# A change to a kernel

A Trainium2 kernel in raw Bass. Each change is traced through the code before it is run; then its result is given, and at the end why.

## The inputs

From the reference program:

~~~python
D_MODEL = 1024
BATCH = 1
SEQ = 1024
DEPTH = 2
CHUNK = 64
N_META = 16
HEAD_DIM = 64
N_GROUPS = 4
GROUP_W = D_MODEL // N_GROUPS
MIX_W = N_GROUPS * GROUP_W
CONV_K = 3
SWA_HEADS = GROUP_W // HEAD_DIM
SWA_KV_HEADS = SWA_HEADS // 2
SWA_GQA = SWA_HEADS // SWA_KV_HEADS
SWA_WINDOW = 128
SWA_WIN_CHUNKS = SWA_WINDOW // CHUNK
ROPE_THETA = 500000.0
ROPE_DIMS = HEAD_DIM // 4
RET_HEADS = GROUP_W // HEAD_DIM
RET_THETA = 10000.0
RET_EPS = 1e-6
RWKV_HEADS = GROUP_W // HEAD_DIM
DECAY_LORA = 32
A_LORA = 32
V_LORA = 32
G_LORA = 64
RWKV_GN_EPS = 64e-5
D_FF = 256 * round(8 * D_MODEL / 3 / 256)
LN_EPS = 1e-5
ALPHA = (2 * DEPTH) ** 0.25
BETA = (8 * DEPTH) ** -0.25
CONV_P = 3 * GROUP_W
SWA_P = SWA_HEADS * HEAD_DIM + 2 * SWA_KV_HEADS * HEAD_DIM
RET_P = 4 * GROUP_W
RWKV_SIZES = (GROUP_W, GROUP_W, GROUP_W, DECAY_LORA, A_LORA, G_LORA)
RWKV_P = sum(RWKV_SIZES)
IN_SIZES = (CONV_P, SWA_P, RET_P, RWKV_P)
IN_P = sum(IN_SIZES)
~~~

The reference program's inputs, by name, type and shape:

~~~text
x: float32 [1, 1024, 1024]
meta_tokens: float32 [16, 1024]
ln_in_g: float32 [1024]
ln_in_b: float32 [1024]
w_in: float32 [2, 1024, 3200]
conv_w: float32 [2, 3, 256]
swa_sinks: float32 [2, 4]
rwkv_mu: float32 [2, 896]
rwkv_w0: float32 [2, 256]
rwkv_w_up: float32 [2, 32, 256]
rwkv_a0: float32 [2, 256]
rwkv_a_up: float32 [2, 32, 256]
rwkv_g_up: float32 [2, 64, 256]
rwkv_k_k: float32 [2, 256]
rwkv_k_a: float32 [2, 256]
rwkv_r_k: float32 [2, 4, 64]
rwkv_gn_w: float32 [2, 256]
rwkv_gn_b: float32 [2, 256]
rwkv_v0: float32 [1, 256]
rwkv_v_down: float32 [1, 256, 32]
rwkv_v_up: float32 [1, 32, 256]
w_out: float32 [2, 1024, 1024]
ln1_g: float32 [2, 1024]
ln1_b: float32 [2, 1024]
ffn_w_up: float32 [2, 1024, 5632]
ffn_conv_w: float32 [2, 3, 5632]
ffn_w_down: float32 [2, 2816, 1024]
ln2_g: float32 [2, 1024]
ln2_b: float32 [2, 1024]
~~~

## The kernel

This version passes the check below. Parts that the changes do not touch are left out, as marked.

~~~python
from contextlib import ExitStack
import concourse.bass as bass
import numpy as np
from concourse import mybir
F32 = mybir.dt.float32
ALU = mybir.AluOpType
ACT = mybir.ActivationFunctionType
AX = mybir.AxisListType
DEPTH, D, META, SEQ = 2, 1024, 16, 1024
TOK = META + SEQ
P = 128
KD = D // P
D_FF = 2816
KF = D_FF // P
NUP = 2 * KF
HD = 64
ALPHA = (2 * DEPTH) ** 0.25
LN_EPS, RET_EPS, GN_EPS = 1e-5, 1e-6, 64e-5
DECAY_SCALE = float(np.exp(-0.5))
NEG = -1e30
SLOTS = 5
CHUNKS = [(0, META + 2 * P)] + [(META + 2 * P * c, 2 * P) for c in range(1, 4)]
NCH = len(CHUNKS)
CW = CHUNKS[0][1]
NU = DEPTH * NCH
NT = 1 + SEQ // P
TILES = [(0, META)] + [(META + P * j, P) for j in range(SEQ // P)]
def layer_of(u):
    return u // NCH
def chunk_of(u):
    return CHUNKS[u % NCH]
def span_of(u, ph):
    t0, n = chunk_of(u)
    skip = (META if ph else META - 2) if u == NCH else 0
    return t0 + skip, n - skip
def width(u, name):
    if name[:3] == "out" or name[:2] == "up":
        return span_of(u, 0)[1]
    return span_of(u, 1)[1] if name[:2] == "dn" else chunk_of(u)[1]
def tiles_of(u):
    c = u % NCH
    if c == 0:
        return [(0, 0, META), (1, META, P), (2, META + P, P)]
    return [(2 * c + 1, 0, P), (2 * c + 2, P, P)]
def nth_tile(u, j):
    return layer_of(u) * NT + j
def tiles_before(u):
    return nth_tile(u, tiles_of(u)[0][0])
IN_TILES = ["lo", "r0", "r1", "k0", "k1", "v0", "v1", "cc0", "cx0", "cb0", "cc1", "cx1", "cb1",
            "rq0", "rq1", "rk0", "rk1", "rv0", "rv1", "rg0", "rg1", "sq0", "sq1", "sk", "sv"]
N_IN = len(IN_TILES)
UNIQUE = N_IN + KD + NUP + KF
MIX_PART = ["lo", "r0", "r1", "k0", "k1", "v0", "v1"]
RET_PART = ["rq0", "rq1", "rk0", "rk1", "rv0", "rv1", "rg0", "rg1"]
CONV_PART = ["cc0", "cx0", "cb0", "cc1", "cx1", "cb1"]
SWA_PART = ["sq0", "sq1", "sk", "sv"]
def input_part(u):
    if u == 0:
        return MIX_PART + RET_PART + SWA_PART + CONV_PART
    return MIX_PART + ([] if u == 1 else RET_PART) + CONV_PART + SWA_PART
def in_order(u):
    out = []
    for name in input_part(u):
        out.append(name)
    return out
SMALL_BANK = dict(lw0=2, la0=3, lw1=5, la1=6, lg0=4, lg1=7, ss0=2, ss1=3, lt=4, lv0=5, lv1=6, bo0=2, bo1=3)
def small_order(u):
    return [name for name in SMALL_BANK if layer_of(u) or name not in ("lt", "lv0", "lv1")]
def last_small(u):
    return "lv1" if layer_of(u) else "ss1"
def small_by_vector(name):
    return name[0] == "b"
SMALL_AT, SMALL_FREED, SMALL_PREV = {}, {}, {}
# ... lines 74 to 82 left out
RWKV_START, INPUT_START, SIDE_START, ATTENTION_START = 12, 14, 20, 31
def all_blocks():
    out = [(0, name) for name in in_order(0)] + [(1, name) for name in RET_PART]
    for u in range(NU - 1):
        out += [(u, f"out{m}") for m in range(KD)]
        out += [(u + 1, name) for name in in_order(u + 1)]
        out += [(u, f"up{f}") for f in range(NUP)]
        if u == NU - 2:
            out += [(u + 1, f"out{m}") for m in range(KD)]
        out += [(u, f"dn{m}") for m in range(KD)]
    out += [(NU - 1, f"up{f}") for f in range(NUP)]
    return out + [(NU - 1, f"dn{m}") for m in range(KD)]
def nth_norm(i):
    return {2 * NU - 3: 2 * NU - 2, 2 * NU - 2: 2 * NU - 3}.get(i, i)
WARM = 22
LAST_VAR = 12
DOWN_ENDS = {(KF * m + KF - 1) // KD: m for m in range(KD)}
BLOCKS = all_blocks()
AT = {key: i for i, key in enumerate(BLOCKS)}
assert len(AT) == len(BLOCKS)
def by_vector(name):
    return name[:3] == "out" or name[:2] == "dn"
MEAN_BANK, VAR_BANK = 5, 4
FREED = []
# ... lines 107 to 123 left out
USES = all_uses()
LEVELS = 5
def levels_of(j):
    return 3 if j == 0 else LEVELS
def groups_of(u):
    tiles = tiles_of(u)
    return [tiles[:1], tiles[1:]] if u % NCH == 0 else [tiles]
def nth_group(u, i):
    return layer_of(u) * (NCH + 1) + (u % NCH + 1 if u % NCH else i)
def levels_before(group):
    return sum(levels_of(0 if g % (NCH + 1) == 0 else 1) for g in range(group))
C_SIZES = dict(ident=128, eps=3, zero=2, first_end=0, ones=128, maskML=2 * HD, lvl=LEVELS * HD,
               m2=HD, m2T=HD, i64=HD, reset=CW, mean=128, dmask=512, qdec=256, kdec=256, kdecM=256, glen=4, swmask=208, swmask1=208)
C_AT = {}
for _c, _s in C_SIZES.items():
    C_AT[_c] = sum(C_SIZES[m] for m in C_AT)
NC_COLS = sum(C_SIZES.values())
P_SIZES = dict(mu=7, w0=2, a0=2, v0=2, k_k=2, k_a=2, r_k=2, gn_w=2, gn_b=2, conv=6, ffn=3 * NUP, sink=4,
               up=256, vdown=64, vup=256, ln1=2 * KD, ln2=2 * KD)
P_AT = {}
for _c, _s in P_SIZES.items():
    P_AT[_c] = sum(P_SIZES[m] for m in P_AT)
NP_COLS = sum(P_SIZES.values())
ROW = {name: i for i, name in enumerate(
    ["lo", "r0", "r1", "k0", "k1", "v0", "v1", "q0", "q1", "b0", "b1", "lg0", "lg1", "bo0", "bo1", "pr0", "pr1",
     "rq0", "rq1", "rk0", "rk1", "rv0", "rv1", "rg0", "rg1", "qd0", "qd1", "sq0", "sq1"])}
NROW = len(ROW)
MIXED = ["lo", "r0", "r1", "k0", "k1", "v0", "v1"]
TEMP = dict(d0=0, d1=1, p0=2, p1=3, sk=4, cc1=5, cx1=6, cb1=7, cc0=8, cx0=9, cb0=10, lv0=11, lv1=12, lt=13,
            m70=14, m71=15, m60=16, m61=17, s0=18, s1=19, la0=20, la1=21, tq0=18, tq1=19, tk=20)
KPAD = META + HD
WIN = KPAD + P
def alongside(main, *sides):
    for _ in main:
        for side in sides:
            next(side, None)
def together(main, *sides):
    alongside(main, *sides)
    rest(*sides)
def rest(*sides):
    live = list(sides)
    while live:
        live = [side for side in live if next(side, "ended") != "ended"]
def advance(program, steps):
    for _ in range(steps):
        next(program, None)
def chain(*programs):
    for program in programs:
        yield from program
def until_attention(u):
    for _ in range(ATTENTION_START - SIDE_START - 11 if u == 0 else 0):
        yield
def late(steps, program):
    for _ in range(steps):
        yield
    yield from program
def build(nc, x, meta, weights, params, ln_in, ln_rows, consts, tables, out):
    with ExitStack() as ctx:
        def sb(name, cols):
            return ctx.enter_context(nc.sbuf_tensor(name, [P, cols], F32))
# ... lines 184 to 203 left out
        YW = sb("YW", 768)
        SC = sb("SC", 4 * WIN)[:, :].rearrange("p (h s) -> p h s", h=4)
# ... lines 206 to 209 left out
        par = sb("par", DEPTH * NP_COLS)
        small = sb("small", 300)
        ln_in_sb = sb("ln_in_cols", 2 * KD)
        BK = wset[:, 0:1024].rearrange("p (i t m k) -> p i t m k", i=2, t=2, m=2)
        X = wset[:, 1024:2048].rearrange("p (i h k) -> p i h k", i=2, h=4)
        S1 = wset[:, 2048:3072].rearrange("p (i h m s) -> p i h m s", i=2, h=4, m=2)
        TT = wset[:, 3072:4096].rearrange("p (m i h s) -> p i h m s", i=2, h=4, m=2)
        Y1 = wset[:, 4096:4608]
        GT = wset[:, 4096:4352].rearrange("p (c t k) -> p c t k", c=2, t=2)
# ... lines 219 to 221 left out
        ET = wset[:, 5376:5632].rearrange("p (t s) -> p t s", t=2)
        ysq = wset[:, 0:768]
        PR = prpt[:, 0:4 * WIN].rearrange("p (h s) -> p h s", h=4)
        PT = prpt[:, 1024:2048].rearrange("p (m h s) -> p m h s", m=2, h=4)
# ... lines 226 to 229 left out
        def c(name, n=None):
            a = C_AT[name]
            return con[:, a:a + (n or C_SIZES[name])]
        def pc(u, name, i=0):
            a = layer_of(u) * NP_COLS + P_AT[name] + i
            return par[:, a:a + 1]
        def pcs(u, name):
            a = layer_of(u) * NP_COLS + P_AT[name]
            return par[:, a:a + P_SIZES[name]]
        def row(name, n, a=0):
            return rows[:, ROW[name], 2 + a:2 + a + n]
        def row2(name, n, a=0):
            return rows[:, ROW[name + "0"]:ROW[name + "0"] + 2, 2 + a:2 + a + n]
        def temp(name, n):
            return gT[:, TEMP[name], 0:n]
        def temp2(name, n):
            return gT[:, TEMP[name + "0"]:TEMP[name + "0"] + 2, 0:n]
        ident = c("ident")
        eps_ln, eps_ret, eps_gn = (con[:, C_AT["eps"] + i:C_AT["eps"] + i + 1] for i in range(3))
        psum = ctx.enter_context(nc.psum_tensor("psum", [P, 8, 512], F32))
        def bank(b):
            return psum[:, b, :]
        R0, R1, R2, R3, BX, BY = 2, 3, 4, 5, 6, 7
        at = [0]
        def small_cols(n):
            at[0] += n
            return small[:, at[0] - n:at[0]]
        bn3, mv3, sd3, rstd3 = ([small_cols(n) for _ in range(3)] for n in (12, 2, 1, 1))
        PCp = small_cols(36).rearrange("p (t c) -> p t c", t=2)
        ws1, ws2, ws3 = (small_cols(12) for _ in range(3))
        bn_end, mv_end = small_cols(96).rearrange("p (i s) -> p i s", i=2), small_cols(4).rearrange("p (i s) -> p i s", i=2)
        sd_end, rstd_end, warm = small_cols(2), small_cols(2), small_cols(1)
        mx, nm, rsum, es, den, rden, sk4 = (small_cols(4) for _ in range(7))
        def sem(name):
            return ctx.enter_context(nc.semaphore(name))
        S = {name: sem(name) for name in (
            "blk", "evA", "evV", "small", "smallA", "smallV", "down_k", "mixed", "halo7", "lo_act", "kx", "ksq", "rkp", "cum", "dexp",
            "conv", "vec", "r_turn", "a_turn", "k_turn", "r_rope", "r_qd", "a_rope", "fconv", "g_silu", "glu",
            "dm_sum", "n_mean", "n_mean_out", "n_var", "n_var_out", "ln_cent", "ln_sq", "ln_sqs", "ln_rstd", "ln_norm", "ln_hT",
            "w_tr", "w_trc", "w_s1", "w_s2", "w_mask1", "w_mask2", "w_t0", "w_unit", "w_pool", "w_y1", "w_y1m", "w_tt",
            "w_ttc", "w_lkv", "w_lkvc", "w_au", "w_auc", "w_get", "w_gt1", "w_gts", "w_ets", "w_fc", "w_z", "w_znew",
            "w_y", "w_yc", "w_cent", "w_sq", "w_ssq", "w_sd", "w_norm", "w_yT", "w_yTc", "w_mix",
            "r_tr", "r_kc", "r_vc", "r_sc", "r_sm", "r_state", "r_o", "r_oc", "r_ssq", "r_sd", "r_mix",
            "a_kept", "a_window", "a_vt", "a_vtc", "a_sc", "a_scm", "a_max", "a_exp", "a_es", "a_pn", "a_pt", "a_ptc",
            "a_oT", "a_mix",
            "in_first", "in_ident", "in_con", "in_par", "in_bn", "in_mv", "in_sd", "in_rstd", "in_norm", "in_T", "in_hT", "in_hT_v", "init",
            "tab_loaded", "end_rows", "end_tok", "end_stats", "end_mv", "end_sd", "end_cent", "end_tile", "end_T", "end_a", "end_v")}
        s_slot = [sem(f"slot{i}_loaded") for i in range(SLOTS)]
        s_x = [sem(f"in_x{j}") for j in range(NT)]
        s_out = [sem(f"out_done{i}") for i in range(2)]
        block = ctx.enter_context(nc.Block())
        def input_rows(j):
            if j == 0:
                return wset[:META, 0:D].rearrange("p (k d) -> p k d", k=KD)
            return hT[:, :, TILES[j][0]:TILES[j][0] + P]
        def load_input(j, eng):
            src = x[0, P * (j - 1):P * j, :] if j else meta
            eng.dma_start(input_rows(j), src.rearrange("s (k d) -> s k d", k=KD)).then_inc(s_x[j], 16)
        def later_inputs(u, input_tile):
            return [input_tile(j) for j, _, _ in tiles_of(u + 2)] if u + 2 < NCH else []
        def turned(a, b):
            return [(a[32 * g:32 * g + 32], b[32 * (g ^ 1):32 * (g ^ 1) + 32]) for g in range(4)]
        def freed_sem(i):
            return S["evV" if by_vector(BLOCKS[i][1]) else "evA"]
        def chunks_in(n):
            return [(cc, min(n, HD), slice(HD * cc, HD * cc + min(n, HD))) for cc in range(max(n // HD, 1))]
        def part(l, h):
            return (h // 2, h % 2) if l % 2 else (h % 2, h // 2)
        def exchanged(l, h):
            return 0 < l < LEVELS and part(l, h)[0] == 1
        def part_at(l, i, h):
            return HD * (2 * i + part(l, h)[1])
        def y1_at(ng, l, i, h):
            if ng == 2 and l:
                return 256 * part(l, h)[0] + part_at(l, i, h)
            return 256 * i + HD * h
        def znew_before(nth):
            return sum(1 if i % NT == 0 else 2 for i in range(nth))
        def end_bank(i, m):
            return bank(R0 + 2 * i + m // 4)[:, (m % 4) * P:(m % 4 + 1) * P]
        def last_tiles():
            return [(u, j, off) for u in range(NU - NCH, NU) for j, off, n in tiles_of(u) if j]
        @block.sync
        def _(sp):
            def turn_retention(u):
                n, r = chunk_of(u)[1], ROW["rq0"]
                sp.wait_ge(S["r_rope"], 4 * u)
                sp.wait_ge(S["evA"], FREED[AT[u, "rk1"]])
                for dst, src in turned(raw[:, 0:4, 0:n], rows[:, r:r + 4, 2:2 + n]):
                    sp.dma_start(dst, src).then_inc(S["r_turn"], 16)
            def turn_attention(u):
                n, r, t = chunk_of(u)[1], ROW["sq0"], TEMP["tq0"]
                sp.wait_ge(S["smallV"], SMALL_FREED[u, "bo1"])
                sp.wait_ge(S["evA"], FREED[AT[u, "sq1"]])
                for dst, src in turned(gT[:, t:t + 2, 0:n], rows[:, r:r + 2, 2:2 + n]):
                    sp.dma_start(dst, src).then_inc(S["a_turn"], 16)
            def turn_key(u):
                n = chunk_of(u)[1]
                sp.wait_ge(S["evA"], FREED[AT[u, "sk"]])
                for dst, src in turned(temp("tk", n), temp("sk", n)):
                    sp.dma_start(dst, src).then_inc(S["k_turn"], 16)
# ... lines 331 to 336 left out
            for i, (l, which, u, name, q) in enumerate(USES):
# ... lines 338 to 352 left out
                if i == 2:
                    sp.dma_start(con[:, first:], consts[:, first:]).then_inc(S["in_con"], 16)
                if name == ("rg1" if u == 1 else "lo"):
                    t0, n = chunk_of(u)
                    if u:
# ... lines 358 to 389 left out
            def store(u):
                for i, (uu, j, off) in enumerate(last_tiles()):
                    if uu == u:
                        if u == NU - 1:
                            g.wait_ge(S["end_tile"], j - NT + 3)
                        else:
                            g.wait_ge(S["end_a"], i + 1)
                            g.wait_ge(S["end_v"], i + 1)
                        g.dma_start(out[0, P * (j - 1):P * j, :], obuf[:, i % 2, :]).then_inc(s_out[i % 2], 16)
# ... lines 399 to 408 left out
        def _(a):
            act = a.activation
            def evac(u, name, dst, func=ACT.Copy, bias=None, parts=P):
                i, n = AT[u, name], width(u, name)
                a.wait_ge(S["blk"], i + 1)
                kw = {} if bias is None else dict(bias=bias[:parts])
                act(dst[:parts], psum[:parts, i % 2, :n], func, **kw).then_inc(S["evA"], 1)
            def input_tile(j):
                t0, n = TILES[j]
# ... lines 418 to 430 left out
            def ln_squares(i):
                t0, n = span_of(i // 2, i % 2)
                for m in range(KD):
                    a.wait_ge(S["ln_cent"], KD * nth_norm(i) + m + 1)
                    if m >= 3:
                        a.wait_ge(S["ln_sqs"], 7 * nth_norm(i) + max(m - 3, 1))
                    act(sqb[:, m % 3, :n], hT[:, m, t0:t0 + n], ACT.Square).then_inc(S["ln_sq"], 1)
                    yield
            def ln_root(i):
                n = span_of(i // 2, i % 2)[1]
                a.wait_ge(S["n_var"], nth_norm(i) + 1)
                act(rstdT[:, :n], bank(VAR_BANK)[:, :n], ACT.Sqrt, bias=eps_ln).then_inc(S["n_var_out"], 1)
            def ln_affine(i):
                u, ph = divmod(i, 2)
                t0, n = span_of(u, ph)
                gb = pcs(u, "ln2" if ph else "ln1")
                for m in range(KD):
                    a.wait_ge(S["ln_norm"], KD * nth_norm(i) + m + 1)
                    act(hT[:, m, t0:t0 + n], hT[:, m, t0:t0 + n], ACT.Identity, bias=gb[:, KD + m:KD + m + 1],
                        scale=gb[:, m:m + 1]).then_inc(S["ln_hT"], 1)
            def small(u, name, dst, func=ACT.Copy, bias=None, parts=P):
                n = chunk_of(u)[1]
                a.wait_ge(S["small"], SMALL_AT[u, name] + 1)
                kw = {} if bias is None else dict(bias=bias[:parts])
                act(dst[:parts], psum[:parts, SMALL_BANK[name], :n], func, **kw).then_inc(S["smallA"], 1)
            def project(u):
                n, l = chunk_of(u)[1], layer_of(u)
                squares = ln_squares(2 * (u - 1)) if u else iter(())
                def feature(name):
                    i = AT[u, name]
                    a.wait_ge(S["blk"], i + 1)
                    act(last7[:, u % 2, MIXED.index(name):MIXED.index(name) + 1], psum[:, i % 2, n - 1:n], ACT.Copy)
                    act(row(name, n), psum[:, i % 2, :n], ACT.Copy).then_inc(S["evA"], 1)
                def fine():
                    return range(2 if u == 0 else 0)
# ... lines 466 to 469 left out
                for i, name in enumerate(input_part(u)):
                    if u == 0 and i >= RWKV_START:
                        yield
                    if i == 2:
                        a.wait_ge(S["mixed"], 7 * u + 1)
                        act(row("lo", n)[0:32], row("lo", n)[0:32], ACT.Tanh).then_inc(S["lo_act"], 1)
                        act(row("lo", n)[64:128], row("lo", n)[64:128], ACT.Sigmoid).then_inc(S["lo_act"], 1)
                    if u and i == 10:
                        ln_root(2 * (u - 1))
# ... lines 479 to 513 left out
            def values(u):
                n = chunk_of(u)[1]
                i, first = AT[u, "sv"], n - 2 * P
                a.wait_ge(S["a_kept"], u + 1)
                a.wait_ge(S["blk"], i + 1)
                if first:
                    act(vbuf[:, :, 0:META], psum[:, i % 2, None, 0:META].broadcast_to([P, 2, META]), ACT.Copy)
                act(vbuf[:, :, KPAD:], psum[:, i % 2, first:n].rearrange("p (b s) -> p b s", b=2), ACT.Copy).then_inc(S["evA"], 1)
            def project_retention(u):
                n = chunk_of(u)[1]
                a.wait_ge(S["r_mix"], u)
                for name in RET_PART:
                    yield
                    evac(u, name, row(name, n), ACT.Silu if name[1] == "g" else ACT.Copy)
                    yield
            def copy_parts(l, dst, col):
                src = psum[:, R0:R0 + 2, col:col + 256]
                if l % 2:
                    return act(dst.rearrange("p i (x a) s -> p x i (a s)", x=2),
                               src.rearrange("p x (i q) -> p x i q", i=2), ACT.Copy)
                return act(dst.rearrange("p i (a x) s -> p x (i a) s", x=2), src.rearrange("p x (g s) -> p x g s", s=HD), ACT.Copy)
            def heads_out(Y, i, n, even, odd):
                y = Y[:n, i * 256:(i + 1) * 256].rearrange("p (t h k) -> p t h k", t=2, h=2)
                act(y[:, :, 0], even[:n, 0:128].rearrange("p (t k) -> p t k", t=2), ACT.Copy)
                return act(y[:, :, 1], odd[:n, 0:128].rearrange("p (t k) -> p t k", t=2), ACT.Copy)
            def rwkv(u):
                for gi, group in enumerate(groups_of(u)):
# ... lines 541 to 593 left out
                    a.wait_ge(S["w_au"], g_ + 1)
                    act(Xg, psum[:n, R2:R2 + ng, :].rearrange("p i (h k) -> p (i h) k", h=4), ACT.Copy).then_inc(S["w_auc"], 1)
                    yield
                    for j, off, n in group:
# ... lines 598 to 632 left out
            def side(u):
# ... lines 634 to 646 left out
                a.wait_ge(S["r_ssq"], u + 1)
                act(rsd[:, :, :n], psum[:, BX:BX + 2, :n], ACT.Sqrt, bias=eps_ret, scale=1.0 / HD).then_inc(S["r_sd"], 1)
                yield
                yield
# ... lines 651 to 677 left out
            def finish_tiles(u):
                for i, (uu, j, off) in enumerate(last_tiles()):
                    if uu == u:
                        a.wait_ge(S["end_T"], 2 * i + 1)
                        if i >= 2:
                            a.wait_ge(s_out[i % 2], 16 * (i // 2))
                        act(obuf[:, i % 2, 0:512], bank(BX), ACT.Copy).then_inc(S["end_a"], 1)
                        yield
                        yield
            def ffn(u):
# ... lines 688 to 690 left out
                def silu(m):
                    a.wait_ge(S["fconv"], NUP * u + 2 * m + 2)
                    act(tmpG[:, m % 2, :n], tmpG[:, m % 2, :n], ACT.Silu).then_inc(S["g_silu"], 1)
                for f in range(NUP):
                    i, buf = AT[u, f"up{f}"], raw[:, f % 4, :]
                    if NUP * u + f >= 4:
                        a.wait_ge(S["fconv"], NUP * u + f - 3)
                    act(buf[:, 0:2], last2[:, (u - 1) % 2, f, :] if u % NCH else c("zero"), ACT.Copy)
                    a.wait_ge(S["blk"], i + 1)
                    act(last2[:, u % 2, f, :], psum[:, i % 2, n - 2:n], ACT.Copy)
                    act(buf[:, 2:2 + n], psum[:, i % 2, :n], ACT.Copy).then_inc(S["evA"], 1)
                    if f % 2 == 0 and f:
                        silu(f // 2 - 1)
# ... lines 704 to 741 left out
            a.wait_ge(S["end_mv"], 2)
            act(sd_end, mv_end[:, :, 1], ACT.Sqrt, bias=eps_ln).then_inc(S["end_sd"], 1)
        @block.tensor
        def _(pe):
            mm = pe.matmul
            used = [0]
            def next_slot():
                i = used[0]
                used[0] += 1
                pe.wait_ge(s_slot[i % SLOTS], 16 * (i // SLOTS + 1))
                return slots[:, i % SLOTS, :]
            def bank_free(i):
                if i >= 2:
                    pe.wait_ge(freed_sem(i - 2), FREED[i - 2])
            def transpose(dst, src, n):
                return pe.transpose(dst, src, ident[:n, :n])
            def feature(u, name, pairs, steps_after=()):
                i, n = AT[u, name], width(u, name)
                bank_free(i)
                for k, (lhsT, rhs) in enumerate(pairs):
                    ins = mm(psum[:, i % 2, :n], lhsT, rhs, start=k == 0, stop=k == len(pairs) - 1)
                    if k in steps_after:
                        yield
                ins.then_inc(S["blk"], 1)
            def dense(u, name, src, steps_after=()):
                w = next_slot()
                yield from feature(u, name, [(w[:, k * P:(k + 1) * P], src[k]) for k in range(KD)], steps_after)
            def small(u, name, pairs, parts=P):
                prev, b, n = SMALL_PREV[u, name], SMALL_BANK[name], chunk_of(u)[1]
                if u and b in (MEAN_BANK, VAR_BANK):
                    norm_banks_free()
                if prev:
                    pe.wait_ge(S["smallV" if small_by_vector(prev) else "smallA"], SMALL_FREED[u, prev])
                for k, (lhsT, rhs) in enumerate(pairs):
                    ins = mm(psum[:parts, b, :n], lhsT, rhs, start=k == 0, stop=k == len(pairs) - 1)
                ins.then_inc(S["small"], 1)
            def h_of(u):
                t0, n = chunk_of(u)
                return [hT[:, k, t0:t0 + n] for k in range(KD)]
            sums = dict(n_mean=0, n_var=0)
            def norm_banks_free():
                pe.wait_ge(S["n_mean_out"], sums["n_mean"])
                if sums["n_var"]:
                    pe.wait_ge(S["n_var_out"], sums["n_var"])
            def ln_mean(i):
                n, inst = span_of(i // 2, i % 2)[1], nth_norm(i)
                pe.wait_ge(S["dm_sum"], 7 * inst + 7)
                if inst:
                    pe.wait_ge(S["n_mean_out"], inst)
                mm(bank(MEAN_BANK)[:, :n], c("mean"), xsum[:, inst % 2, :n], start=True, stop=True).then_inc(S["n_mean"], 1)
                sums["n_mean"] += 1
            def ln_var(i):
                n, inst = span_of(i // 2, i % 2)[1], nth_norm(i)
                pe.wait_ge(S["ln_sqs"], 7 * inst + 7)
                if inst:
                    pe.wait_ge(S["n_var_out"], inst)
                mm(bank(VAR_BANK)[:, :n], c("mean"), sqsum[:, :n], start=True, stop=True).then_inc(S["n_var"], 1)
                sums["n_var"] += 1
            def input_tile(j):
                t0, n = TILES[j]
                yield
                if j >= 3:
                    yield
                pe.wait_ge(S["in_norm"], j + 1)
                if j >= 3:
                    pe.wait_ge(S["in_hT"], j)
                if j in (3, 4):
                    pe.wait_ge(S["smallA"], SMALL_FREED[0, last_small(0)])
                elif j >= 5:
                    pe.wait_ge(S["a_mix"], tiles_before((j - 1) // 2 - 1) + len(tiles_of((j - 1) // 2 - 1)))
                for k in range(KD):
                    ins = transpose(bank((R0 + 2 * j if j < 3 else BX) + k // 4)[:, (k % 4) * P:(k % 4) * P + n],
                                    input_rows(j)[:n, k, :], n)
                ins.then_inc(S["in_T"], 1)
                yield
            def project(u):
                n, h, l = chunk_of(u)[1], h_of(u), layer_of(u)
                a = l * NP_COLS
                up = par[:, a + P_AT["up"]:a + P_AT["up"] + 256]
                vdown = [par[:, a + P_AT["vdown"] + 32 * ct:a + P_AT["vdown"] + 32 * ct + P] for ct in range(2)]
                vup = par[:, a + P_AT["vup"]:a + P_AT["vup"] + 256]
                if l == 0:
                    pe.wait_ge(S["in_hT"], tiles_of(u)[-1][0] + 1)
                    if u == 0:
                        pe.wait_ge(S["in_hT_v"], 3)
                else:
                    pe.wait_ge(S["ln_hT"], KD * (2 * (u - NCH) + 2))
                for i, name in enumerate(input_part(u)):
                    if u and i == 2:
                        ln_mean(2 * (u - 1))
                    if u and i == 10:
                        pe.wait_ge(S["smallA"], SMALL_FREED[u, "lg0"])
                        ln_var(2 * (u - 1))
                    yield from dense(u, name, h, (3,) if u == 0 and i >= RWKV_START else ())
                    if i == 3:
                        pe.wait_ge(S["in_par"], 16)
                        pe.wait_ge(S["lo_act"], 2 * u + 2)
                        for ranks in ((("lw", 0, 32), ("la", 32, 32)), (("lg", 64, 64),)):
                            for ct in range(2):
                                for tag, base, rank in ranks:
                                    small(u, f"{tag}{ct}",
                                          [(up[base:base + rank, ct * P:(ct + 1) * P], row("lo", n)[base:base + rank])])
                    if i == 6:
                        pe.wait_ge(S["in_con"], 16)
                        pe.wait_ge(S["ksq"], 2 * u + 2)
                        for ct in range(2):
                            small(u, f"ss{ct}", [(c("ones"), temp(f"m6{ct}", n))])
                    if l and i == 7:
                        pe.wait_ge(S["mixed"], 7 * u + 7)
                        small(u, "lt", [(vdown[ct], row(f"v{ct}", n)) for ct in range(2)])
                    if l and i == 8:
                        pe.wait_ge(S["smallA"], SMALL_FREED[u, "lt"])
                        for ct in range(2):
                            small(u, f"lv{ct}", [(vup[:, ct * P:(ct + 1) * P], temp("lt", n))])
                    if i == 10:
                        pe.wait_ge(S["rkp"], 2 * u + 2)
                        for ct in range(2):
                            small(u, f"bo{ct}", [(c("ones"), temp(f"la{ct}", n))])
                    yield
                yield
            def project_retention(u):
                pe.wait_ge(S["in_hT"], tiles_of(u)[-1][0] + 1)
                for name in RET_PART:
                    yield from dense(u, name, h_of(u), (3,))
                    yield
            def tile_out(u, i, j, n):
                nth = nth_tile(u, j)
                if nth:
                    pe.wait_ge(S["w_znew"], znew_before(nth))
                    pe.wait_ge(S["w_yc"], nth)
                for h in range(4) if j else ():
                    ct, pb = h // 2, HD * (h % 2)
                    for cc, w, cs in chunks_in(n):
                        mm(bank(R0 + cc)[pb:pb + HD, ct * HD:(ct + 1) * HD], X[cs, i, h, 0:HD], BK[cs, i, ct, 0, pb:pb + HD],
                           start=True, stop=True)
                for ct in range(2):
                    o = P + ct * HD
                    for h in (2 * ct, 2 * ct + 1):
                        pb = HD * (h % 2)
                        for cc, w, cs in chunks_in(n):
                            mm(bank(R0 + cc)[pb:pb + HD, o:o + HD], BK[cs, i, ct, 1, pb:pb + HD], Vt[i][cs, h * HD:(h + 1) * HD],
                               start=True, stop=False)
                    for h in (2 * ct, 2 * ct + 1):
                        pb = HD * (h % 2)
                        for cc, w, cs in chunks_in(n):
                            mm(bank(R0 + cc)[pb:pb + HD, o:o + HD], BK[cs, i, ct, 0, pb:pb + HD], X[cs, i, h, HD:],
                               start=False, stop=True)
                if j:
                    for h in range(4):
                        ct, pb = h // 2, HD * (h % 2)
                        for cc, w, cs in chunks_in(n):
                            mm(bank(R0 + cc)[pb:pb + HD, 256 + ct * HD:256 + (ct + 1) * HD], X[cs, i, h, 0:HD],
                               S1[cs, i, h, 0, :], start=True, stop=True)
                def y_out(h):
                    return bank(R2 + h % 2)[:, h // 2 * HD:(h // 2 + 1) * HD]
                def to(h, cs):
                    return slice(HD - cs.start, 2 * HD - cs.start) if h % 2 and j else cs
                for ct in range(2):
                    for h in (2 * ct, 2 * ct + 1):
                        for cc, w, cs in chunks_in(n):
                            mm(y_out(h)[to(h, cs)], S2[i][cs, h, 0, :w], Vt[i][cs, h * HD:(h + 1) * HD],
                               start=h < 2, stop=False, skip_group_check=True)
                    for h in (2 * ct, 2 * ct + 1):
                        for cc, w, cs in chunks_in(n):
                            ins = mm(y_out(h)[to(h, cs)], S1[cs, i, h, 0, :w], X[cs, i, h, HD:],
                                     start=False, stop=j == 0, skip_group_check=True)
                ins.then_inc(S["w_get"], 1)
                yield
                if j:
# ... lines 911 to 914 left out
                    for cc in range(2):
                        ci = 1 + 2 * (j - 1) + cc
                        pe.wait_ge(S["w_znew"], znew_before(nth) + cc)
                        for h in range(4):
                            ct, pb = h // 2, HD * (h % 2)
                            ins = mm(bank(R0)[pb:pb + HD, ct * HD:(ct + 1) * HD], GT[pb:pb + HD, cc, ct, :],
                                     Zb[pb:pb + HD, ci % 2, ct, :], start=True, stop=True)
                        ins.then_inc(S["w_z"], 1)
                        for h in range(4):
                            ct, pb = h // 2, HD * (h % 2)
                            ins = mm(y_out(h)[to(h, slice(HD * cc, HD * cc + HD))], ET[pb:pb + HD, ct, HD * cc:HD * cc + HD],
                                     Zb[pb:pb + HD, ci % 2, ct, :], start=False, stop=True, skip_group_check=True)
                        if cc:
# ... lines 928 to 930 left out
            def rwkv(u):
                first = 1 + ROW["lo"]
                pe.wait_ge(S["smallV"], SMALL_FREED[u, "bo1"])
                if u:
                    norm_banks_free()
                for gi, group in enumerate(groups_of(u)):
                    g_, ng, n, j0 = nth_group(u, gi), len(group), group[0][2], group[0][0]
# ... lines 938 to 961 left out
                    def scores(tag, b, col, off):
                        for ct in range(2):
                            for hh in range(2):
                                for cc, w, cs in chunks_in(n):
                                    a0, pb = 2 + off + HD * cc, HD * hh
                                    dst = bank(b + hh)[:, col:col + 256].rearrange("p (t m s) -> p t m s", t=2, m=2)
                                    ins = mm(dst[cs, ct, :, :w], rows[pb:pb + HD, ROW[f"{tag}{ct}"], a0:a0 + w],
                                             rows[pb:pb + HD, first + ct:first + ct + 7:6, a0:a0 + w], start=True, stop=True)
                        return ins
                    def pairs(b, off):
                        for ct in range(2):
                            for hh in range(2):
                                for cc, w, cs in chunks_in(n):
                                    a0, pb = 2 + off + HD * cc, HD * hh
                                    ins = mm(bank(b + hh)[cs, 256 + ct * HD:256 + ct * HD + w],
                                             rows[pb:pb + HD, ROW[f"q{ct}"], a0:a0 + w],
                                             rows[pb:pb + HD, ROW[f"b{ct}"], a0:a0 + w], start=True, stop=True)
                        return ins
# ... lines 980 to 995 left out
                    def at(l, h, cs):
                        return slice(HD - cs.start, 2 * HD - cs.start) if ng == 2 and exchanged(l, h) else cs
                    def y1(l, i, h, cs):
                        a0 = y1_at(ng, l, i, h)
                        return Y1[at(l, h, cs), a0:a0 + w]
                    def to_y1(l, i, h, cs):
                        if ng == 2 and l:
                            b, a0 = R0 + part(l, h)[0], part_at(l, i, h)
                        else:
                            b, a0 = R2, 256 * i + HD * h
                        return bank(b)[at(l, h, cs), a0:a0 + w]
                    def first_product(l, i, h):
                        for _, _, cs in chunks_in(n):
                            ins = mm(to_y1(l, i, h, cs), S1[cs, i, h, 1, :w], TT[cs, i, h, 0, :w], start=True, stop=True)
                        return ins
                    def inverse(l, i, h):
                        if ng == 1:
                            b, a0 = R0, HD * h
                        elif l == 0:
                            b, a0 = R3, 256 * i + HD * h
                        else:
                            b, a0 = R0 + part(l, h)[0], P + part_at(l, i, h)
                        for _, _, cs in chunks_in(n):
                            ins = mm(bank(b)[cs, a0:a0 + w], TT[at(l, h, cs), i, h, 1, :w], y1(l, i, h, cs),
                                     start=True, stop=True)
                        return ins
                    def transposed(l, i, h):
                        if ng == 1:
                            b, a0 = R1, HD * h
                        elif l == 0 or l == levels - 1:
                            b, a0 = R0 + part(max(l, 1), h)[0], part_at(max(l, 1), i, h)
                        else:
                            b, a0 = R0 + h, HD * i
                        for _, _, cs in chunks_in(n):
                            ins = mm(bank(b)[at(l + 1, h, cs), a0:a0 + w], y1(l, i, h, cs), TT[at(l, h, cs), i, h, 1, :w],
                                     start=True, stop=True)
                        return ins
# ... lines 1033 to 1131 left out
                    def out_T(h):
                        return bank(BX)[HD * (h % 2):HD * (h % 2) + HD, h // 2 * P:h // 2 * P + n_]
# ... lines 1134 to 1186 left out
            def finish_tiles(u):
                for i, (uu, j, off) in enumerate(last_tiles()):
                    if uu == u:
                        pe.wait_ge(S["ln_hT"], KD * (nth_norm(2 * u + 1) + 1))
                        pe.wait_ge(S["a_mix"], tiles_before(min(u + 2, NU - 1)) + len(tiles_of(min(u + 2, NU - 1))))
                        if i:
# ... lines 1193 to 1201 left out
            def mixer_out(u):
# ... lines 1203 to 1209 left out
                for m in range(KD):
# ... lines 1211 to 1213 left out
                    if 0 < u < NU - 1 and m == 4:
                        ln_var(2 * u - 1)
            def up(u):
                t0, n = span_of(u, 0)
                h = [hT[:, k, t0:t0 + n] for k in range(KD)]
                pe.wait_ge(S["ln_hT"], KD * (nth_norm(2 * u) + 1))
                for f in range(NUP):
                    rest(dense(u, f"up{f}", h))
                    yield
# ... lines 1223 to 1248 left out
            def to_tokens(u, m):
                pe.wait_ge(S["evV"], FREED[AT[u, f"dn{m}"]])
                if m % 4:
                    pe.wait_ge(S["end_stats"], m)
                for i, (j, off, n) in enumerate(tiles_of(u)):
                    t0 = TILES[j][0]
                    ins = transpose(end_bank(i, m), hT[:, m, t0:t0 + P], P)
                ins.then_inc(S["end_tok"], 1)
            def last_norms(u):
                ln_mean(2 * u + 1)
                for _ in range(LAST_VAR):
                    yield
                ln_var(2 * u + 1)
                for _ in range(5):
                    yield
                yield from finish_tiles(u)
# ... lines 1265 to 1287 left out
        def _(v):
            tt, ts, stt = v.tensor_tensor, v.tensor_scalar, v.scalar_tensor_tensor
            done = [0]
            def step(ins):
                ins.then_inc(S["vec"], 1)
                done[0] += 1
                return done[0]
            def after(k):
                v.wait_ge(S["vec"], k)
            def read_out(u, name):
                v.wait_ge(S["evA"], FREED[AT[u, name]])
# ... lines 1299 to 1323 left out
            def residual(u, m, ph):
                t0, n = span_of(u, ph)
                i, inst = AT[u, f"dn{m}" if ph else f"out{m}"], nth_norm(2 * u + ph)
                x, xs = hT[:, m, t0:t0 + n], xsum[:, inst % 2, :n]
                v.wait_ge(S["blk"], i + 1)
                stt(x, x, ALPHA, psum[:, i % 2, :n], ALU.mult, ALU.add).then_inc(S["evV"], 1)
                if m == 0 or (u, ph) == (NU - 1, 1):
                    return
                v.wait_ge(S["evV"], FREED[i])
                if m > 1:
                    v.wait_ge(S["dm_sum"], 7 * inst + m - 1)
                tt(xs, hT[:, 0, t0:t0 + n] if m == 1 else xs, x, ALU.add).then_inc(S["dm_sum"], 1)
            def ln_center(i):
                u, ph = divmod(i, 2)
                inst = nth_norm(i)
                t0, n = span_of(u, ph)
                v.wait_ge(S["n_mean"], inst + 1)
                v.tensor_copy(meanT[:, :n], bank(MEAN_BANK)[:, :n]).then_inc(S["n_mean_out"], 1)
                v.wait_ge(S["n_mean_out"], inst + 1)
                for m in range(KD + 2):
                    if m < KD:
                        x = hT[:, m, t0:t0 + n]
                        tt(x, x, meanT[:, :n], ALU.subtract).then_inc(S["ln_cent"], 1)
                    if m >= 3:
                        q = m - 2
                        v.wait_ge(S["ln_sq"], KD * inst + q + 1)
                        if q > 1:
                            v.wait_ge(S["ln_sqs"], 7 * inst + q - 1)
                        tt(sqsum[:, :n], sqb[:, 0, :n] if q == 1 else sqsum[:, :n], sqb[:, q % 3, :n],
                           ALU.add).then_inc(S["ln_sqs"], 1)
                    yield
            def ln_normalize(i):
                u, ph = divmod(i, 2)
                inst = nth_norm(i)
                t0, n = span_of(u, ph)
                v.wait_ge(S["n_var_out"], inst + 1)
                v.reciprocal(rstdT[:, :n], rstdT[:, :n]).then_inc(S["ln_rstd"], 1)
                v.wait_ge(S["ln_cent"], KD * (inst + 1))
                v.wait_ge(S["ln_rstd"], inst + 1)
                for m in range(KD):
                    x = hT[:, m, t0:t0 + n]
                    tt(x, x, rstdT[:, :n], ALU.mult).then_inc(S["ln_norm"], 1)
            def project(u):
                t0, n = chunk_of(u)
# ... lines 1368 to 1376 left out
                def mix(name):
                    i = MIXED.index(name)
                    v.wait_ge(S["in_par"], 16)
                    read_out(u, name)
                    if 7 * u + i >= 2:
                        v.wait_ge(S["mixed"], 7 * u + i - 1)
                    d = temp(f"d{i % 2}", n)
                    k = step(tt(d, rows[:, ROW[name], 1:1 + n], row(name, n), ALU.subtract))
                    after(k)
                    stt(row(name, n), d, pc(u, "mu", mu_at[name]), row(name, n), ALU.mult, ALU.add).then_inc(S["mixed"], 1)
                    return 7 * u + i + 1
                def key_scale(ct, k):
                    v.wait_ge(S["mixed"], k)
                    ts(row(f"q{ct}", n), row(f"k{ct}", n), pc(u, "k_k", ct), None, ALU.mult).then_inc(S["kx"], 1)
# ... lines 1391 to 1451 left out
                def rotate_swa(i, x, t):
                    v.wait_ge(S["k_turn" if i == 2 else "a_turn"], 64 * (u + 1))
                    step(tt(x, x, tab[:, 2, :n], ALU.mult))
                    k = step(tt(t, t, tab[:, 3, :n], ALU.mult))
                    after(k)
                    tt(x, x, t, ALU.add).then_inc(S["a_rope"], 1)
# ... lines 1458 to 1499 left out
            def product_out(u, name):
                v.wait_ge(S["small"], SMALL_AT[u, name] + 1)
                return psum[:, SMALL_BANK[name], :chunk_of(u)[1]]
            def rotations(u):
# ... lines 1504 to 1544 left out
            def project_retention(u):
                conv = chain(short_conv(u - 1, 0), short_conv(u - 1, 1))
                for _ in RET_PART:
                    yield
                    next(conv, None)
                    yield
                    next(conv, None)
                rest(conv)
# ... lines 1553 to 1586 left out
            def rwkv(u):
# ... lines 1588 to 1593 left out
                    def masked(dst, b, col):
                        if w == HD:
                            return tt(dst.rearrange("p (t b) m s -> p b t (m s)", b=2),
                                      psum[:, b:b + 2, col:col + 256].rearrange("p b (t s) -> p b t s", t=2),
                                      c("maskML")[:, None, None, :].broadcast_to([P, 2, 2, 2 * HD]), ALU.mult)
                        for hh in range(2):
                            ins = tt(dst[:n, hh::2, :, :w], bank(b + hh)[:, col:col + 256].rearrange(
                                "p (t m s) -> p t m s", t=2, m=2)[:n, :, :, :w], msk, ALU.mult)
                        return ins
# ... lines 1603 to 1635 left out
                def wide(t):
                    return t[:, :4 * nt, None].broadcast_to([P, 4 * nt, HD])
# ... lines 1638 to 1656 left out
                for ct in range(2):
                    m = mixT[:, 6 + ct, :n]
                    k = step(stt(m, m, pc(u, "gn_w", ct), row(f"bo{ct}", n), ALU.mult, ALU.add))
                    after(k)
                    stt(m, m, pc(u, "gn_b", ct), row(f"lg{ct}", n), ALU.add, ALU.mult).then_inc(S["w_mix"], 1)
                yield
            def side(u):
# ... lines 1664 to 1734 left out
            def finish_tiles(u):
                for i, (uu, j, off) in enumerate(last_tiles()):
                    if uu == u:
                        v.wait_ge(S["end_T"], 2 * i + 2)
                        if i >= 2:
                            v.wait_ge(s_out[i % 2], 16 * (i // 2))
                        v.tensor_copy(obuf[:, i % 2, 512:1024], bank(BY)).then_inc(S["end_v"], 1)
                        yield
                        yield
            def mixer_out(u):
                if u == 0:
                    rest(rotations(1))
                program = later_norm(2 * u - 1) if 0 < u < NU - 1 else iter(())
                for m in range(KD):
                    residual(u, m, 0)
                    advance(program, 3)
                rest(program)
            def later_norm(inst):
                yield from ln_center(inst)
                yield
                yield
                yield
                yield
                yield
                ln_normalize(inst)
            def up(u):
                n = span_of(u, 0)[1]
                def glu(m):
                    v.wait_ge(S["g_silu"], KF * u + m + 1)
                    tt(gT[:, m, :n], gT[:, m, :n], tmpG[:, m % 2, :n], ALU.mult).then_inc(S["glu"], 1)
                for f in range(NUP):
                    m, s = divmod(f, 2)
                    src, w = raw[:, f % 4, :], layer_of(u) * NP_COLS + P_AT["ffn"] + 3 * f
                    y = tmpG[:, m % 2, :n] if s else gT[:, m, :n]
                    v.wait_ge(S["evA"], FREED[AT[u, f"up{f}"]])
                    k = step(ts(y, src[:, 2:2 + n], par[:, w + 2:w + 3], None, ALU.mult))
                    after(k)
# ... lines 1772 to 1778 left out
            def down(u):
                for q in range(KF):
                    if u == NU - 1 and q - 1 in DOWN_ENDS:
                        token_stats(DOWN_ENDS[q - 1])
                    if q in DOWN_ENDS:
                        residual(u, DOWN_ENDS[q], 1)
                    if u == NU - 2 and q in DOWN_ENDS and DOWN_ENDS[q] == 0:
                        rest(ln_center(2 * u + 2))
                    if u == NU - 2 and q in DOWN_ENDS and DOWN_ENDS[q] == 3:
                        ln_normalize(2 * u + 2)
                    yield
            def token_stats(m):
                v.wait_ge(S["end_tok"], m + 1)
                for i in range(2):
                    ins = v.bn_stats(bn_end[:, i, 6 * m:6 * m + 6], end_bank(i, m))
                ins.then_inc(S["end_stats"], 1)
            def last_norms(u):
                yield
                yield from ln_center(2 * u + 1)
                for _ in range(LAST_VAR - 10):
                    yield
                ln_normalize(2 * u + 1)
                yield
                yield
                yield
                yield
                yield from finish_tiles(u)
# ... lines 1806 to 1843 left out
def constants():
    con = np.zeros((P, NC_COLS), np.float64)
    def put(name, a):
        a = np.asarray(a, np.float64).reshape(a.shape[0], -1)
        con[:a.shape[0], C_AT[name]:C_AT[name] + a.shape[1]] = a
# ... lines 1849 to 1881 left out
    put("eps", np.tile([LN_EPS, RET_EPS, GN_EPS], (P, 1)))
    pos = np.arange(TOK, dtype=np.float32)
    def rope(dim, theta):
        inv = (1.0 / (np.float32(theta) ** (np.arange(0, dim, 2, dtype=np.float32) / np.float32(dim)))).astype(np.float32)
        ang = (pos[None, :] * inv[:, None]).astype(np.float32).astype(np.float64)
        return np.cos(ang), np.sin(ang)
# ... lines 1888 to 1896 left out
HEAD_ORDER = np.concatenate([np.arange(8), np.arange(16, 40), np.arange(8, 16), np.arange(40, HD)])
def lay_out(i):
    a = {k: np.asarray(v) for k, v in i.items()}
    G = 256
# ... lines 1901 to 1905 left out
        tag, ct = (name, 0) if name in ("lo", "sk", "sv") else (name[:-1], int(name[-1]))
# ... lines 1907 to 1917 left out
    up = a["ffn_w_up"].reshape(DEPTH, KD, P, 2, KF, P).transpose(0, 4, 3, 2, 1, 5)
# ... lines 1919 to 1922 left out
    def put(name, v):
        p[:, :v.shape[1], P_AT[name]:P_AT[name] + v.shape[2]] = v
    def cols(v):
        return v.reshape(DEPTH, -1, P).transpose(0, 2, 1)
# ... lines 1927 to 1945 left out
def kernel(**inputs):
    import concourse.bacc as bacc
    from concourse.bass_utils import run_bass_kernel_spmd
    nc = bacc.Bacc("TRN2", target_bir_lowering=False, num_devices=1)
    arrays = {f"in_{k}": np.ascontiguousarray(v) for k, v in lay_out(inputs).items()}
    args = [nc.dram_tensor(k, v.shape, F32, kind="ExternalInput").ap() for k, v in arrays.items()]
    out = nc.dram_tensor("out_0", (1, SEQ, D), F32, kind="ExternalOutput").ap()
    build(nc, *args, out)
    r = run_bass_kernel_spmd(nc, [arrays], core_ids=[0])
    return r.results[0]["out_0"]
~~~

## The check

Each version is built for the chip and then run in the instruction-level simulator with its race detector on. The run must end, and the outputs must be finite and agree with the reference within bounds. A version can fail by a data race, a semaphore race, a deadlock, NaN or inf, wrong values, a read of memory that it has not written, or a refusal by the build. The simulator fills memory that was never written with NaN and refuses most reads of bytes that still belong to an earlier tile.

## Change 1, to the kernel above

~~~diff
--- before.py
+++ after.py
@@ -265,7 +265,7 @@
         S = {name: sem(name) for name in (
             "blk", "evA", "evV", "small", "smallA", "smallV", "down_k", "mixed", "halo7", "lo_act", "kx", "ksq", "rkp", "cum", "dexp",
             "conv", "vec", "r_turn", "a_turn", "k_turn", "r_rope", "r_qd", "a_rope", "fconv", "g_silu", "glu",
-            "dm_sum", "n_mean", "n_mean_out", "n_var", "n_var_out", "ln_cent", "ln_sq", "ln_sqs", "ln_rstd", "ln_norm", "ln_hT",
+            "dm_sum", "n_mean", "lg_half", "n_mean_out", "n_var", "n_var_out", "ln_cent", "ln_sq", "ln_sqs", "ln_rstd", "ln_norm", "ln_hT",
             "w_tr", "w_trc", "w_s1", "w_s2", "w_mask1", "w_mask2", "w_t0", "w_unit", "w_pool", "w_y1", "w_y1m", "w_tt",
             "w_ttc", "w_lkv", "w_lkvc", "w_au", "w_auc", "w_get", "w_gt1", "w_gts", "w_ets", "w_fc", "w_z", "w_znew",
             "w_y", "w_yc", "w_cent", "w_sq", "w_ssq", "w_sd", "w_norm", "w_yT", "w_yTc", "w_mix",
@@ -775,6 +775,23 @@
                 for k, (lhsT, rhs) in enumerate(pairs):
                     ins = mm(psum[:parts, b, :n], lhsT, rhs, start=k == 0, stop=k == len(pairs) - 1)
                 ins.then_inc(S["small"], 1)
+            def low_rank(u, up, lo, n):
+                def gate(half, ct):
+                    a0 = HD + 32 * half
+                    return mm(psum[:, SMALL_BANK[f"lg{ct}"], :n], up[a0:a0 + 32, ct * P:(ct + 1) * P], lo[a0:a0 + 32],
+                              start=half == ct, stop=half != ct)
+                def rest_of(ct):
+                    for tag, a0 in (("lw", 0), ("la", 32)):
+                        small(u, f"{tag}{ct}", [(up[a0:a0 + 32, ct * P:(ct + 1) * P], lo[a0:a0 + 32])])
+                rest_of(0)
+                if u:
+                    norm_banks_free()
+                for ct in range(2):
+                    gate(ct, ct).then_inc(S["lg_half"], 1)
+                rest_of(1)
+                pe.wait_ge(S["lg_half"], 2 * u + 2)
+                for ct in range(2):
+                    gate(1 - ct, ct).then_inc(S["small"], 1)
             def h_of(u):
                 t0, n = chunk_of(u)
                 return [hT[:, k, t0:t0 + n] for k in range(KD)]
@@ -836,11 +853,7 @@
                     if i == 3:
                         pe.wait_ge(S["in_par"], 16)
                         pe.wait_ge(S["lo_act"], 2 * u + 2)
-                        for ranks in ((("lw", 0, 32), ("la", 32, 32)), (("lg", 64, 64),)):
-                            for ct in range(2):
-                                for tag, base, rank in ranks:
-                                    small(u, f"{tag}{ct}",
-                                          [(up[base:base + rank, ct * P:(ct + 1) * P], row("lo", n)[base:base + rank])])
+                        low_rank(u, up, row("lo", n), n)
                     if i == 6:
                         pe.wait_ge(S["in_con"], 16)
                         pe.wait_ge(S["ksq"], 2 * u + 2)
~~~

### Trace

1. The diff in order.
   - The name list gains a semaphore `lg_half`.
   - The tensor engine gains `low_rank(u, up, lo, n)`. Its inner `gate(half, ct)` is a K=32 matmul into bank 4 (`lg0`) or bank 7 (`lg1`). Its `rest_of(ct)` issues `lw` and `la` through `small`. It also has a call of `norm_banks_free`, two increments of `lg_half`, a wait on it, and two increments of `small`.
   - `project` at `i == 3` loses the triple loop and calls `low_rank(u, up, row("lo", n), n)`.

2. Semaphore count and uniqueness. The dictionary held 15+11+11+12+12+10+11+12+2+13+11 = 120 names. With 5 slot, 9 input and 2 output semaphores the total was 136, now 137, against the 256 on the core, of which some are reserved. `lg_half` is incremented and waited on only in `low_rank`.

3. Order of the increments of `small`. Readers wait for `SMALL_AT[u, name] + 1`. The removed loop issued lw0, la0, lw1, la1, lg0, lg1, and so does `SMALL_BANK` order. The new code issues lw0, la0 in `rest_of(0)`, then two gates that increment only `lg_half`, then lw1, la1, then `gate(1, 0).then_inc(S["small"], 1)` for lg0 and `gate(0, 1)` for lg1. That is six increments in the same order. The Trainium skill's TensorE page says that matmuls complete in program order, so each count still names its product.

4. Which halves are summed? `start=half == ct, stop=half != ct`.
   - First trip, ct=0: `gate(0,0)` reads partitions 64..95 of `up` and `lo`, start=True, bank 4.
   - ct=1: `gate(1,1)` reads 96..127, start=True, bank 7.
   - Second loop, ct=0: `gate(1,0)` reads 96..127, start=False, stop=True, bank 4.
   - ct=1: `gate(0,1)` reads 64..95, start=False, stop=True, bank 7.

   Each bank receives partitions 64..127 exactly once, with columns `ct * P:(ct + 1) * P` matching the bank. The old product was the same K=64 sum; only fp32 rounding order can differ.

5. Are the accumulation bits kept between the halves? Between `gate(0,0)` and `gate(1,0)` the queue holds `gate(1,1)` in bank 7, lw1 in bank 5 and la1 in bank 6. A start clears one 2 KiB bank only. Nothing starts in bank 4 in between, and nothing starts in bank 7 between its two halves. There is no `yield` inside `low_rank`, so no other program of the tensor engine can slip in. The two open groups lie in different banks.

6. Row tiles. K=32 operands starting at 64 and at 96 use different row tiles, and the skill's PSUM page says that two TensorE writes from different row tiles of one tiling mode into one bank and quadrant collide. Can `gate(0,0)` (row tile 64) and `gate(1,0)` (row tile 96) overlap in bank 4? Between them stands `pe.wait_ge(S["lg_half"], 2 * u + 2)`. The increments are attached to the matmuls themselves, so they mean completion. Counts: u=0 reaches 2 and waits for 2; u=3 reaches 8 and waits for 8; u=7 reaches 16 and waits for 16. `project` handles each u once, and `i == 3` occurs once, since every `input_part` has more than four names. The full count 2u+2 needs both first halves, so bank 7 is covered too.

7. Other close pairs: la0 (row tile 32, bank 3) beside `gate(0,0)` (bank 4); `gate(1,1)` (bank 7) beside lw1 (row tile 0, bank 5); la1 (bank 6) beside `gate(1,0)` (bank 4); then `gate(0,1)` in bank 7. Neighbours always use different banks. After the call the next dense product goes to bank 0 or 1, while the ss products go to banks 2 and 3.

8. Waits dropped by leaving `small` for lg0 and lg1. `small` would wait on `SMALL_FREED[u, prev]` if `prev` exists. The table building is left out, but `SMALL_FREED[u, prev]` uses the same u, and in `SMALL_BANK` nothing before lg0 has bank 4 and nothing before lg1 has bank 7. So no previous user within the unit exists, and that wait had nothing to carry. The other wait, `norm_banks_free`, applied to bank 4. The new code has `if u: norm_banks_free()` before the first gate.

9. Does that earlier call suffice and not hang? At `i == 3`, `ln_mean(2 * (u - 1))` has been issued at `i == 2`; `sums` does not change until `ln_var` at `i == 10`. The old lw1 (bank 5) already made this call directly after la0, so the wait stands at the same point of the queue with the same numbers. It covers the scalar `Sqrt` read of bank 4 through `n_var_out`. lw1 repeats it at no cost.

10. The first halves now precede lw1 and la1. Could they have relied on a wait in those? lw1 in bank 5 and la1 in bank 6 have no previous `small` product in the unit; lw1's only wait was the one just placed earlier. So banks 4 and 7 are written behind the same waits as before. For u=0 the transposes used banks 4 and 7, closed by `in_hT` at 3 and `in_hT_v` at 3. For later units the guarding of banks 4 and 7 against `rwkv` and `side` lies partly in left-out lines, but the set of waits passed before the first gate is unchanged.

11. Later users of those banks. `lt` writes bank 4 at `i == 7` through `small`, behind the freeing of lg0. The scalar read of lg0 waits for the `small` increment, which is on the second half. No engine is released to read on `lg_half`, so no one sees a half sum.

12. Could the self wait hang? `lg_half` is raised by matmuls already issued ahead of it on the same queue, and their only needs were passed. Nothing downstream is required.

13. Operands. `lo` is the `row("lo", n)` view, `[P, n]` with n at most 272 fp32, within a bank of 512. Rows 96..127 lie inside `lo` and `up`, both 128 partitions. Both operands start at the same partition, and the skill's TensorE page allows row tiles at 0, 32, 64 and 96. Sigmoid is applied to `[64:128]`, and `pe.wait_ge(S["lo_act"], 2 * u + 2)` still comes first, as does `in_par`. Names: `small` and `norm_banks_free` share the enclosing function, and the latter is bound before `low_rank` is called. What the builder says of a start at 96 is not shown beyond that rule.

14. Weighing. The riskiest new access is `gate(1, 0)`, which accumulates from row tile 96 into bank 4 after row tile 64 wrote it. `pe.wait_ge(S["lg_half"], 2 * u + 2)` closes it, with increments attached to both first halves. The counts, sums and bank waits all come out right. The remaining doubt is a build rule about partition 96, which no printed line supports. The forecast is a pass.

Verdict before the run: it passes the check (chance of passing: 85 in 100).

### Result

The version passed the check.

## Why change 1 passed

A near version failed with a data race:

~~~text
PsumBankConflict: PSUM bank conflict (core 0): PE WRITE(psum) and the earlier PE WRITE(psum) both use PSUM bank 4, partitions 0-31, and nothing orders them: the earlier instruction is PE instruction #81 and engine PE is only synchronized with PE instructions through #62. PSUM collision: two Tensor Engine matmuls from different row tiles (stationary operands at SBUF partitions 64 and 96, tiling mode 32x128) write the same PSUM bank quadrant (partitions 0-127 and 0-127) without ordering. The PE array runs different row tiles of one tiling mode concurrently; on trn2 this is NRT error 1004 (PSUM_COLLISION) at 4 or more fp32 columns per matmul and silently wrong sums at 1-2 columns.
[cut]
~~~

From that version to this one:

~~~diff
--- before.py
+++ after.py
@@ -266,5 +266,5 @@
             "blk", "evA", "evV", "small", "smallA", "smallV", "down_k", "mixed", "halo7", "lo_act", "kx", "ksq", "rkp", "cum", "dexp",
             "conv", "vec", "r_turn", "a_turn", "k_turn", "r_rope", "r_qd", "a_rope", "fconv", "g_silu", "glu",
-            "dm_sum", "n_mean", "n_mean_out", "n_var", "n_var_out", "ln_cent", "ln_sq", "ln_sqs", "ln_rstd", "ln_norm", "ln_hT",
+            "dm_sum", "n_mean", "lg_half", "n_mean_out", "n_var", "n_var_out", "ln_cent", "ln_sq", "ln_sqs", "ln_rstd", "ln_norm", "ln_hT",
             "w_tr", "w_trc", "w_s1", "w_s2", "w_mask1", "w_mask2", "w_t0", "w_unit", "w_pool", "w_y1", "w_y1m", "w_tt",
             "w_ttc", "w_lkv", "w_lkvc", "w_au", "w_auc", "w_get", "w_gt1", "w_gts", "w_ets", "w_fc", "w_z", "w_znew",
@@ -781,13 +781,16 @@
                     return mm(psum[:, SMALL_BANK[f"lg{ct}"], :n], up[a0:a0 + 32, ct * P:(ct + 1) * P], lo[a0:a0 + 32],
                               start=half == ct, stop=half != ct)
-                for ct in range(2):
+                def rest_of(ct):
                     for tag, a0 in (("lw", 0), ("la", 32)):
                         small(u, f"{tag}{ct}", [(up[a0:a0 + 32, ct * P:(ct + 1) * P], lo[a0:a0 + 32])])
-                    if ct == 0:
-                        for gct in range(2):
-                            gate(gct, gct)
-                    else:
-                        for gct in range(2):
-                            gate(1 - gct, gct).then_inc(S["small"], 1)
+                rest_of(0)
+                if u:
+                    norm_banks_free()
+                for ct in range(2):
+                    gate(ct, ct).then_inc(S["lg_half"], 1)
+                rest_of(1)
+                pe.wait_ge(S["lg_half"], 2 * u + 2)
+                for ct in range(2):
+                    gate(1 - ct, ct).then_inc(S["small"], 1)
             def h_of(u):
                 t0, n = chunk_of(u)
~~~

The place most likely to break is the second half of each gate product. `gate(ct, ct)` opens bank 4 with operands at partition 64 and bank 7 with operands at 96. `gate(1 - ct, ct)` then adds to the same bank from the other row tile.

The deciding rule is in the message and on the PSUM page: two TensorE writes from different row tiles of one tiling mode into one bank and quadrant must be ordered, and software has to order them. In-order issue and completion do not keep the two writes apart.

Here each first half carries `.then_inc(S["lg_half"], 1)`, and `pe.wait_ge(S["lg_half"], 2 * u + 2)` stands before both second halves. The count adds two per unit, so it is met only when both are complete.

The near version issued bare `gate(gct, gct)` and later `gate(1 - gct, gct)` with no wait on the first halves. Its message names bank 4, operands at partitions 64 and 96, and PE synchronised only through #62 while the earlier write is #81. The intervening `lw1` and `la1` products ordered nothing.

The kernel before the change was safe because one matmul read all 64 rows for each gate.

This version also adds `norm_banks_free()` before the first gate when `u` is nonzero. The failing message concerns only the row tiles; leaving that call out alone is not run.

On a chip. No chip run of this version is shown, and a pass in the simulator leaves that open.

The trace in hindsight. The forecast was right. Step 6 decided it: different row tiles, one bank, and a wait that covers both first halves, reaching 2, 8 and 16 for u = 0, 3 and 7. Steps 4 and 5 correctly close the sums and the accumulation bits. The semaphore total recounts to 136 before and 137 after.

Steps 8 and 11 lean on the left-out building of `SMALL_FREED` and `SMALL_PREV`; step 10 says openly that the guards against `rwkv` and `side` are partly unseen. The pass settles for the checker the doubt in step 13 about operands starting at partition 96.

To carry over. When a change splits a matmul's contraction over row tiles of one tiling mode that accumulate in one PSUM bank and quadrant, check that a wait that covers the first half's completion, or an explicit drain, stands before the second half, even though both are on the tensor engine.
